# A change to a kernel

A Trainium2 kernel in raw Bass. Each change is traced through the code before it is run; then its result is given, and at the end why.

## The inputs

From the reference program:

~~~python
D_MODEL = 1024
BATCH = 1
SEQ = 2048
DEPTH = 2
DEC_BATCH = 8
DEC_SEQ = 4
PAST_LEN = 2048
PAGE_SIZE = 128
N_AB = (DEPTH + 1) // 2
N_C = DEPTH // 2
EPS = 1e-6
NEG_INF = -1e30
CHUNK = 64
A_HEADS = 8
A_KV_HEADS = 2
A_HEAD_DIM = 64
A_ROPE_DIM = A_HEAD_DIM // 4
ROPE_THETA = 500000.0
IDX_HEADS = 4
IDX_DIM = 64
IDX_ROPE_DIM = IDX_DIM // 4
TOPK_MAX = 256
Q_BLOCK = 128
A_WIDTH = A_HEADS * A_HEAD_DIM
A_KV_WIDTH = A_KV_HEADS * A_HEAD_DIM
IDX_Q_WIDTH = IDX_HEADS * IDX_DIM
B_HEADS = 4
B_QK_DIM = 64
B_V_DIM = 128
B_QK_WIDTH = B_HEADS * B_QK_DIM
B_WIDTH = B_HEADS * B_V_DIM
RET_THETA = 10000.0
C_QK_HEADS = 4
C_V_HEADS = 8
C_QK_DIM = 128
C_V_DIM = 128
C_QK_WIDTH = C_QK_HEADS * C_QK_DIM
C_WIDTH = C_V_HEADS * C_V_DIM
CONV_W = 4
C_CONV_DIM = 2 * C_QK_WIDTH + C_WIDTH
AB_SIZES = (A_WIDTH, A_KV_WIDTH, A_KV_WIDTH, IDX_Q_WIDTH, IDX_DIM, IDX_HEADS, A_WIDTH,
            B_QK_WIDTH, B_QK_WIDTH, B_WIDTH, B_WIDTH)
AB_IN = sum(AB_SIZES)
C_IN = sum(C_SIZES)
def setup_inputs(seed: int = 0) -> dict:
    key = jax.random.key(seed)
    ks = iter(jax.random.split(key, 24))
    def nrm(shape, scale):
        return scale * jax.random.normal(next(ks), shape, F32)
    n_pages = PAST_LEN // PAGE_SIZE
    n_pool = (DEC_BATCH * n_pages * 5) // 4
    page_table = jax.random.permutation(next(ks), n_pool)[:DEC_BATCH * n_pages]
    page_table = page_table.reshape(DEC_BATCH, n_pages).astype(jnp.int32)
    a_log = jnp.log(jax.random.uniform(next(ks), (N_C, C_V_HEADS), F32, 1.0, 16.0))
    dt = jnp.exp(jax.random.uniform(next(ks), (N_C, C_V_HEADS), F32, math.log(1e-3), math.log(1e-1)))
    dt_bias = dt + jnp.log(-jnp.expm1(-dt))
    return {
        'x_prompt': nrm((BATCH, SEQ, D_MODEL), 1.0),
        'x_sample': nrm((DEC_BATCH, DEC_SEQ, D_MODEL), 1.0),
        'cache_k': nrm((N_AB, n_pool, PAGE_SIZE, A_KV_HEADS, A_HEAD_DIM), 1.0),
        'cache_v': nrm((N_AB, n_pool, PAGE_SIZE, A_KV_HEADS, A_HEAD_DIM), 1.0),
        'cache_kidx': nrm((N_AB, n_pool, PAGE_SIZE, IDX_DIM), 1.0),
        'state_ret': nrm((N_AB, DEC_BATCH, B_HEADS, B_QK_DIM, B_V_DIM), 0.3),
        'state_gdn': nrm((N_C, DEC_BATCH, C_V_HEADS, C_QK_DIM, C_V_DIM), 0.1),
        'state_conv': nrm((N_C, DEC_BATCH, CONV_W - 1, C_CONV_DIM), 1.0),
        'page_table': page_table,
        'norm_w': 1.0 + nrm((DEPTH, D_MODEL), 0.02),
        'w_in_ab': nrm((N_AB, D_MODEL, AB_IN), D_MODEL ** -0.5),
        'w_out_ab': nrm((N_AB, AB_OUT, D_MODEL), AB_OUT ** -0.5),
        'gn_ret': 1.0 + nrm((N_AB, B_WIDTH), 0.02),
        'w_in_c': nrm((N_C, D_MODEL, C_IN), D_MODEL ** -0.5),
        'conv_w': nrm((N_C, CONV_W, C_CONV_DIM), CONV_W ** -0.5),
        'a_log': a_log,
        'dt_bias': dt_bias,
        'gdn_norm': 1.0 + nrm((N_C, C_V_DIM), 0.02),
        'w_out_c': nrm((N_C, C_WIDTH, D_MODEL), C_WIDTH ** -0.5),
        'final_norm': 1.0 + nrm((D_MODEL,), 0.02),
    }
def setup_inputs(seed=0):
    import zlib
    import numpy as np
    out = dict(_drawn_inputs(seed))
    spreads = {}
    factors = {'gn_ret': 5.357,
     'gdn_norm': 21.254,
     'final_norm': 8.0,
     'cache_k': 3.282,
     'cache_kidx': 2.733}
    for name, (base, spread) in spreads.items():
        noise = np.random.default_rng([zlib.crc32(name.encode()), seed]).standard_normal(out[name].shape)
        drawn = base * np.exp(spread * noise) if base else spread * noise
        out[name] = __import__('jax').numpy.asarray(drawn.astype(out[name].dtype))
    for name, factor in factors.items():
        out[name] = (out[name] * factor).astype(out[name].dtype)
    return out
~~~

## The kernel

This version passes the check below. Parts that the changes do not touch are left out, as marked.

~~~python
import concourse.bass as bass
from concourse import mybir
from contextlib import ExitStack
import numpy as np
FP = mybir.dt.float32
BF = mybir.dt.bfloat16
I32 = mybir.dt.int32
ALU = mybir.AluOpType
ACT = mybir.ActivationFunctionType
AX = mybir.AxisListType.X
ds = bass.ds
P = 128
D = 1024
KD = D // P
SEQ, DB, DT = 2048, 8, 4
NT = SEQ // P
ROWS = (NT + 1) * P
SR = DB * DT
# ... lines 19 to 27 left out
C_QB, C_KB, C_VB, C_ZB = 1604, 1860, 2116, 2628
# ... lines 29 to 32 left out
GROUPS = 4
GT = NT // GROUPS
# ... lines 35 to 39 left out
def constants():
# ... lines 41 to 44 left out
    half = HD // 4 // 2
# ... lines 46 to 53 left out
    half = 32
# ... lines 55 to 73 left out
def after(n):
    return n + START
def link_in(eng, sem):
    n = [0]
    def link(ins=None):
        n[0] += 1
        if ins is None:
            eng.sem_inc(sem, 1)
        else:
            ins.then_inc(sem, 1)
        eng.wait_ge(sem, n[0])
# ... lines 85 to 91 left out
        return pe.matmul(out, src, ident, start=True, stop=True)
    return pe.transpose(out, src, ident)
def layer0_project(nc, io, S, w_b):
    ctx = ExitStack()
    with ctx:
        def sb(name, shape, dt=FP):
            return ctx.enter_context(nc.sbuf_tensor(name, shape, dt))
# ... lines 99 to 103 left out
        ident = sb("ident0", [P, P])
# ... lines 105 to 142 left out
        def _(act):
# ... lines 144 to 151 left out
            def turned(t, s, q):
                act.wait_ge(S["hT_stored%d" % s], after(16 * q))
                act.wait_ge(S["m_ps"], after(NU * (t - 1)) if not isinstance(t, int) or t > 1 else after(0))
                for u in range(2):
                    act.wait_ge(S["xT_ps"], after(2 * t + u + 1))
                    for k in range(4):
                        c = 4 * u + k
                        ins = act.activation(hT[:, s, c, :], PT[u][:, k * P:(k + 1) * P], ACT.Copy,
                                             scale=nw0[:, c:c + 1])
# ... lines 161 to 244 left out
def layer0_mixers(nc, io, S, w_b):
    ctx = ExitStack()
    with ctx:
        def sb(name, shape, dt=FP):
            return ctx.enter_context(nc.sbuf_tensor(name, shape, dt))
# ... lines 250 to 256 left out
        ident = sb("ident", [P, P])
# ... lines 258 to 300 left out
        PO, PR = ps("PO"), ps("PR")
# ... lines 302 to 473 left out
        def _(dve):
            link, fresh = link_in(dve, S["dve_link"])
            def front(t, U, NK, last=None):
# ... lines 477 to 501 left out
                for a in range(2):
                    kv = kd[:, :, :].rearrange("p (c a) d -> p a c d", a=2)[:, a, :, a * HD:(a + 1) * HD]
                    src = pr[:, C_KB:C_KB + 256].rearrange("p (c a d) -> p a c d", a=2, d=HD)[:, a]
# ... lines 505 to 699 left out
NBLK = CC // P
# ... lines 701 to 736 left out
def layer0_samples(nc, io, S):
    ctx = ExitStack()
    with ctx:
        def sb(name, shape, dt=FP):
            return ctx.enter_context(nc.sbuf_tensor(name, shape, dt))
# ... lines 742 to 767 left out
        ident = sb("ident4", [P, P])
# ... lines 769 to 800 left out
        PO = [ps("SO0"), ps("SO1")]
# ... lines 802 to 1061 left out
        def _(dve):
# ... lines 1063 to 1084 left out
            for a in range(2):
                kv = kd.rearrange("p (c a) d -> p a c d", a=2)[:, a, :, a * HD:(a + 1) * HD]
                src = pr[:, C_KB:C_KB + 256].rearrange("p (c a d) -> p a c d", a=2, d=HD)[:, a]
# ... lines 1088 to 1095 left out
            for n in range(3):
                src = PO[0][:, n * P:(n + 1) * P].rearrange("p (r t) -> p r t", t=SR).unsqueeze(1)\
# ... lines 1098 to 1141 left out
            def tails(n, dst):
                for a in range(2):
                    lo = a * HD
                    src = PO[1][lo:lo + HD, n * SR + a * (SR // 2):n * SR + (a + 1) * (SR // 2)]
# ... lines 1146 to 1221 left out
def layer0_out_and_conv(nc, io, S, ab_all):
    ctx = ExitStack()
    with ctx:
        def sb(name, shape, dt=FP):
            return ctx.enter_context(nc.sbuf_tensor(name, shape, dt))
# ... lines 1227 to 1243 left out
        ident = sb("ident2", [P, P])
# ... lines 1245 to 1261 left out
        def _(sp):
# ... lines 1263 to 1284 left out
            def blocks(G, n):
                for b in range(NBLK):
                    u = NBLK * G + b
                    sp.wait_ge(S["crow_ready"], after(u + 1))
                    for s in range(n):
                        sp.dma_start(io["c_all"][ds((G * GT + s) * P, P), b * P:(b + 1) * P],
                                     crow[:, b % 2, s * P:(s + 1) * P]).then_inc(S["c_stored%d" % (b % 2)], 16)
# ... lines 1292 to 1314 left out
        def _(pe):
# ... lines 1316 to 1350 left out
            def blocks(G, n):
                N = n * P
                for b in range(NBLK + 2):
                    u = G * NBLK + b
                    if b < NBLK:
                        pe.wait_ge(S["raw_ready"], after(u - 1) if b >= 2 else after(G * NBLK))
                        for c in range(KD):
                            ins = pe.matmul(PB[b % 2][:, 0:N], w_c[:, c, b * P:(b + 1) * P], hT[:, c, 0:N],
                                            start=(c == 0), stop=(c == KD - 1))
                        ins.then_inc(S["blk_ps"], 1)
                    if b >= 2:
                        v = u - 2
                        pe.wait_ge(S["cv_ready"], after(v + 1))
                        if b >= 4:
                            pe.wait_ge(S["crow_ready"], after(v - 1))
                        elif b == 2:
                            pe.wait_ge(S["z_free"], after(3 * (G * GT + n)))
                        for s in range(n):
                            ins = pe.transpose(PA[b % 2][:, s * P:(s + 1) * P], cva[:, b % 2, s * P:(s + 1) * P],
                                               ident[:, :])
                        ins.then_inc(S["crow_ps"], 1)
# ... lines 1372 to 1407 left out
        def _(act):
            def z_gate(T, G):
                for n in range(2):
# ... lines 1411 to 1413 left out
                    act.activation(cvt[:, 0:512], PA[n][:, :], ACT.Tanh, scale=0.5).then_inc(S["zt_ready"], 1)
            def blocks(G, n):
                N = n * P
                act.wait_ge(S["z_free"], after(3 * (G * GT + n)))
                for b in range(NBLK):
                    u = G * NBLK + b
                    act.wait_ge(S["blk_ps"], after(u + 1))
                    act.wait_ge(S["tail_kept"], after(u - 1) if b >= 2 else after(G * NBLK))
                    act.wait_ge(S["cvh_ready"], after(u - 1) if b >= 2 else after(G * NBLK))
                    act.copy(raw[:, b % 2, 3:3 + N], PB[b % 2][:, 0:N]).then_inc(S["raw_ready"], 1)
                    if b:
                        tanh_and_rows(u - 1, b - 1, N)
                tanh_and_rows(G * NBLK + NBLK - 1, NBLK - 1, N)
# ... lines 1427 to 1440 left out
            def sub_front(T):
# ... lines 1442 to 1450 left out
                act.activation(hn[:, :], y1[:, :], ACT.Copy, scale=rstd).then_inc(S["hn2_ready"], 1)
            def sub_back(T, s):
                for u in range(2):
                    act.wait_ge(S["hT2_ps"], after(2 * T + u + 1))
                    for k in range(4):
                        c = 4 * u + k
                        ins = act.activation(hT[:, c, s * P:(s + 1) * P], PT[u][:, k * P:(k + 1) * P], ACT.Copy,
                                             scale=nw1[:, c:c + 1])
# ... lines 1459 to 1465 left out
            for q in range(4):
                act.wait_ge(S["cs_ps"], after(q + 1))
                act.copy(crw[0:3, q * 512:(q + 1) * 512], PT[0][0:3, :]).then_inc(S["cs_ready"], 1)
            group(GROUPS, 1)
            for q in range(4):
                act.wait_ge(S["cs_ps"], after(4 + q + 1))
                act.copy(crw[:, q * 512:(q + 1) * 512], PT[0][0:DB * 3, :]).then_inc(S["cs_ready"], 1)
        @block.vector
        def _(dve):
# ... lines 1475 to 1483 left out
            def z_gate(T):
# ... lines 1485 to 1495 left out
                dve.tensor_copy(ab_all[:, ds(T, 1), :], PA[0][:, 0:16].unsqueeze(1)).then_inc(S["z_free"], 1)
            def blocks(G, n, sample=False):
                N = n * P
# ... lines 1499 to 1543 left out
            def rows(G, u, b, N):
                dve.wait_ge(S["crow_ps"], after(u + 1))
                before = (16 * GT * (GROUPS * NBLK // 2) + 16 * (b // 2)) if N == P else 16 * GT * (G * (NBLK // 2) + b // 2)
                dve.wait_ge(S["c_stored%d" % (b % 2)], after(before))
                dve.tensor_copy(crow[:, b % 2, 0:N], PA[b % 2][:, 0:N]).then_inc(S["crow_ready"], 1)
# ... lines 1549 to 1579 left out
GH = 8
DELTA_TILES = NT + 1
SB = 32
# ... lines 1583 to 1586 left out
def delta_constants():
# ... lines 1588 to 1597 left out
    unit = np.zeros((P, 8, SB), f)
# ... lines 1599 to 1603 left out
def layer1_delta(nc, io, S, ab_all):
    ctx = ExitStack()
    with ctx:
        def sb(name, shape, dt=FP):
            return ctx.enter_context(nc.sbuf_tensor(name, shape, dt))
# ... lines 1609 to 1612 left out
        X = sb("X", [P, GH, P])
# ... lines 1614 to 1617 left out
        qkn = sb("qkn", [P, GH, P])
        qkT = sb("qkT", [P, 3, GH, P])
        QKD = sb("QKD", [P, 2, GH, P])
        XT = sb("XT", [P, 2, GH, P])
        kt = sb("kt", [P, 3, GH, P])
# ... lines 1623 to 1626 left out
        oT = sb("oT", [P, GH, P])
# ... lines 1628 to 1633 left out
        y2 = sb("y2", [P, D])
        yo = sb("yo", [P, D])
# ... lines 1636 to 1643 stand in the diff
        own = sb("own32_t", [P, P // SB])
        dm = sb("dmask_t", [P, 7, P])
        ident = sb("ident3", [P, P])
# ... lines 1647 to 1655 left out
        ekt = sb("ekt", [P, DELTA_TILES, GH])
# ... lines 1657 to 1669 left out
        L = [ps("RL0"), ps("RL1"), ps("RL2"), ps("RL3")]
# ... lines 1671 to 1674 left out
        def half(x, g):
            return x[:, 4 * g:4 * g + 4, :].rearrange("p h d -> p (h d)")
# ... lines 1677 to 1682 left out
        def live(t):
            return 0 <= t <= NT
        def prompt(t):
            return live(t) and t != SPOS
        def rows(t):
            return NT if t == SPOS else t if t < SPOS else t - 1
        def before(t):
            return t if t <= SPOS else t - 1
        def kslot(t):
            return 2 if t == SPOS else before(t) % 2
        @block.sync
        def _(sp):
            for dst_, src in ((ident[:, :], io["ident"]), (dm[:, :, :].rearrange("p a b -> p (a b)"), io["dmask"]),
# ... lines 1696 to 1701 left out
                sp.dma_start(dst_, src, allow_slow_non_contiguous=True).then_inc(S["c3_loaded"], 16)
            def qk_rows(t):
                sp.wait_ge(S["qkn_ready"], after(t))
                sp.dma_start(cqk[:, :], io["c_all"][rows(t) * P:(rows(t) + 1) * P, 0:D]).then_inc(S["cqk_loaded"], 16)
            def gc_rows(t):
                sp.wait_ge(S["dif_ready"], after(t))
                sp.dma_start(flat(gcb), io["gc_rows"][rows(t):rows(t) + 1, :].partition_broadcast(P),
                             allow_slow_non_contiguous=True).then_inc(S["gcb_loaded"], 16)
# ... lines 1710 to 1713 left out
            def gate_rows(t):
                sp.wait_ge(S["og_ready"], after(t))
                sp.dma_start(zgt[:, :], io["zg_all"][rows(t) * P:(rows(t) + 1) * P, :]).then_inc(S["zg3_loaded"], 16)
            def y1_rows(t):
                sp.wait_ge(S["y2_ready"], after(2 * t))
                sp.dma_start(y1t[:, :], io["y1_all"][rows(t) * P:(rows(t) + 1) * P, :]).then_inc(S["y13_loaded"], 16)
            def store(t):
                sp.wait_ge(S["yo_ready"], after(t + 1))
                sp.dma_start(io["y_all"][rows(t) * P:(rows(t) + 1) * P, :], yo[:, :]).then_inc(S["yo_stored"], 16)
# ... lines 1723 to 1735 left out
            qk_rows(0)
            sp.wait_ge(S["gcr_ready"], after(2))
            sp.dma_start(io["gc_rows"][0:NT, :].rearrange("t (h p) -> (t h) p", p=P), gcr[:, 0, :])\
              .then_inc(S["gcr_stored"], 16)
            sp.dma_start(io["gc_rows"][NT:NT + 1, :].rearrange("t (h p) -> (t h) p", p=P), gcr[0:GH, 1, :])\
              .then_inc(S["gcr_stored"], 16)
            sp.wait_ge(S["gcr_stored"], after(32))
            gc_rows(0)
# ... lines 1744 to 1749 stand in the diff
                        sp.wait_ge(S["sr_ps"], after(b - SGS + 1))
# ... lines 1751 to 1759 stand in the diff
                if t == 1:
                    for b in range(SGS):
                        state_in(b)
                if live(t - 2):
# ... lines 1764 to 1771 stand in the diff
            sp.dma_start(io["gdn_prompt"].rearrange("h d e -> d h e"), state[:, :, :]).then_inc(S["st_stored"], 16)
            store(NT)
# ... lines 1774 to 1778 left out
        def _(pe):
            def key_reads(t):
                pe.wait_ge(S["st_upd"], after(2 * before(t)))
                pe.wait_ge(S["o_ready"], after(2 * t))
                pe.wait_ge(S["qkT_ready"], after(2 * t + 2))
# ... lines 1784 to 1797 left out
            def level5_first(t):
                pe.wait_ge(S["x_ready"], after(t + 1))
                pe.wait_ge(S["MT_ready"], after(min(t + 2, NT + 1)))
                for lo in (0, 64):
                    for h in range(GH):
                        ins = pe.matmul(L[0][lo + 32:lo + 64, h * 32:(h + 1) * 32], MT[lo:lo + 32, t % 2, h, lo + 32:lo + 64],
                                        X[lo:lo + 32, h, lo:lo + 32], start=True, stop=True)
                ins.then_inc(S["p5_ps"], 1)
            def level5_second(t):
                pe.wait_ge(S["xt_ready"], after(2 * t + 2))
                pe.wait_ge(S["p5_sb"], after(before(t) + 1))
# ... lines 1809 to 1815 left out
            def level6_first(t):
                pe.wait_ge(S["x5_ready"], after(before(t) + 1))
# ... lines 1818 to 1820 left out
                ins.then_inc(S["p6_ps"], 1)
            def level6_second(t):
                pe.wait_ge(S["p6_sb"], after(before(t) + 1))
                pe.wait_ge(S["QKD_ready"], after(min(t + 2, NT + 1)))
# ... lines 1825 to 1828 left out
            def solved(t):
                if prompt(t):
                    pe.wait_ge(S["x6_ready"], after(before(t) + 1))
                else:
                    pe.wait_ge(S["qs_read"], after(2 * t + 2))
                pe.wait_ge(S["xt_ready"], after(2 * t + 2))
# ... lines 1835 to 1840 left out
            def state_update(t):
                pe.wait_ge(S["kt_ready"], after(t + 1))
                for g in range(2):
                    pe.wait_ge(S["vn_ready"], after(2 * t + g + 1))
                    for k in range(4):
                        h = 4 * g + k
                        ins = pe.matmul(C[g][:, k * P:(k + 1) * P], kt[:, kslot(t), h, :], vn[:, h, :], start=True, stop=True)
                    ins.then_inc(S["su_ps"], 1)
            def outputs(t):
                pe.wait_ge(S["QKD_ready"], after(t + 1))
                pe.wait_ge(S["vn_ready"], after(2 * t + 2))
                pe.wait_ge(S["qs_read"], after(2 * t + 2))
                for g in range(2):
                    if g and prompt(t):
                        pe.wait_ge(S["st_upd"], after(2 * before(t) + 1))
                    for k in range(4):
                        h = 4 * g + k
                        ins = pe.matmul(C[2 - 2 * g][:, k * P:(k + 1) * P], QKD[:, t % 2, h, :], vn[:, h, :], start=True,
                                        stop=True)
# ... lines 1860 to 1880 stand in the diff
                ins.then_inc(S["qk_ps"], 1)
            def turn_x(t):
                pe.wait_ge(S["x_ready"], after(t + 1))
                if live(t - 2):
                    pe.wait_ge(S["oT_ready"], after(2 * (t - 2) + 2))
                pe.wait_ge(S["qkT_ready"], after(2 * min(t + 2, NT + 1)))
                for g in range(2):
                    for k in range(4):
                        ins = pe.transpose(L[1 + g][:, k * P:(k + 1) * P], X[:, 4 * g + k, :], ident[:, :])
# ... lines 1890 to 1900 stand in the diff
                    pe.wait_ge(S["oT_ready"], after(2 * t + 2))
                    pe.wait_ge(S["y2_ready"], after(2 * t + n))
                for c in chunks:
                    ins = pe.matmul(PJ[:, :], oT[:, c, :], w_co[:, c, n * 512:(n + 1) * 512], start=(c == 0),
# ... lines 1905 to 1922 left out
            def sample_update(parts):
                for i in parts:
                    if i == 0:
                        pe.wait_ge(S["kt_ready"], after(SPOS + 1))
# ... lines 1927 to 1939 left out
            for r in range(2):
                pe.matmul(L[r][:, 0:NT * GH], dm[:, M_TRI + r, :], g_all[:, 0:NT, :].rearrange("p t h -> p (t h)"),
                          start=True, stop=True)
                pe.matmul(L[r][:, NT * GH:(NT + 1) * GH], dm[:, M_TRI_S + r, :], g_all[:, NT, :], start=True, stop=True)\
                  .then_inc(S["gc_ps"], 1)
            pe.wait_ge(S["gc_sb"], after(1))
            pe.transpose(L[2][:, 0:P], g_all[:, 0:NT, :].rearrange("p t h -> p (t h)"), ident[:, :]).then_inc(S["gcr_ps"], 1)
            pe.transpose(L[3][0:GH, 0:P], g_all[:, NT, :], ident[:, :]).then_inc(S["gcr_ps"], 1)
            pe.wait_ge(S["gcr_ready"], after(2))
            pe.wait_ge(S["gl_sb"], after(1))
            for t in range(-2, NT + 2):
                if prompt(t):
                    key_reads(t)
                    query_reads(t, 0)
                if t == SPOS:
# ... lines 1955 to 1986 stand in the diff
                    project(t - 1, 1, range(0, 4))
                if t == SPOS:
                    sample_update(range(2, 4))
                if prompt(t + 1):
# ... lines 1991 to 1993 left out
                if prompt(t + 1):
# ... lines 1995 to 2002 left out
        def _(act):
            def squares(t):
                act.wait_ge(S["y2_ready"], after(2 * t + 2))
                act.wait_ge(S["fr_ready"], after(t))
# ... lines 2007 to 2013 stand in the diff
                act.wait_ge(S["u5_ps"], after(before(t)))
                act.wait_ge(S["p5_ps"], after(before(t) + 1))
                for lo in (32, 96):
                    ins = act.copy(flat(P5[lo:lo + 32, :, :]), L[0][lo:lo + 32, 0:256])
                ins.then_inc(S["p5_sb"], 1)
            def level6_first(t):
                act.wait_ge(S["u6_ps"], after(before(t)))
                act.wait_ge(S["p6_ps"], after(before(t) + 1))
                act.copy(flat(P6[64:128, :, :]), L[2][64:128, :]).then_inc(S["p6_sb"], 1)
            def level6_second(t):
                act.wait_ge(S["u6_ps"], after(before(t) + 1))
                act.activation(XT[0:64, t % 2, :, 64:128], L[3][0:64, :].rearrange("p (h d) -> p h d", d=64), ACT.Copy,
                               scale=-1.0).then_inc(S["x6_ready"], 1)
            def query_reads(t, g):
                act.wait_ge(S["qs_ps"], after(2 * before(t) + g + 1))
                act.wait_ge(S["o_ready"], after(2 * t))
                for k in range(4):
                    h = 4 * g + k
                    ins = act.activation(qsd[:, h, :], C[2][:, k * P:(k + 1) * P], ACT.Copy, scale=egc[:, rows(t), h:h + 1])
                ins.then_inc(S["qs_read"], 1)
            def sample_query_reads():
                act.wait_ge(S["o_ready"], after(2 * SPOS))
                for g in range(2):
                    act.wait_ge(S["ks_ps"], after(2 * SPOS + g + 1))
                    act.copy(half(qsd[0:SR], g), C[g][SR:2 * SR, :]).then_inc(S["qs_read"], 1)
            def decays(t):
                act.wait_ge(S["dif_ready"], after(t + 1))
                act.activation(flat(dec), flat(dec), ACT.Exp).then_inc(S["dec_ready"], 1)
            def solved(t):
                act.wait_ge(S["o_ps"], after(2 * t))
                for g in range(2):
                    act.wait_ge(S["vn_ps"], after(2 * t + g + 1))
                    act.copy(half(vn, g), C[g][:, :]).then_inc(S["vn_ready"], 1)
# ... lines 2047 to 2053 stand in the diff
                for q in range(4):
                    ins = act.copy(Cc[32 * q:32 * q + 32, :, :], MT[32 * q:32 * q + 32, t % 2, :, 32 * q:32 * q + 32])
                ins.then_inc(S["cc_ready"], 1)
# ... lines 2057 to 2059 left out
                act.activation(sq[:, :], flat(o[:, :, :]), ACT.Square).then_inc(S["o_sq"], 1)
            def turned_o(t):
# ... lines 2062 to 2072 stand in the diff
                        act.wait_ge(S["vn_ps"], after(2 * SPOS + 2))
                    if i == 1:
# ... lines 2075 to 2077 left out
                    act.activation(flat(vnm[i % 2][0:SR]), flat(vn[0:SR]), ACT.Copy, scale=bsel[0:SR, b:b + 1])\
# ... lines 2079 to 2082 left out
            act.activation(lg16[:, :, :], lg16[:, :, :], ACT.Exp, scale=-1.0).then_inc(S["pre_a"], 1)
# ... lines 2084 to 2086 left out
            act.copy(gcr[:, 0, :], L[2][:, 0:P]).then_inc(S["gcr_ready"], 1)
            act.copy(gcr[0:GH, 1, :], L[3][0:GH, 0:P]).then_inc(S["gcr_ready"], 1)
            act.wait_ge(S["gl_sb"], after(1))
# ... lines 2090 to 2125 stand in the diff
        @block.vector
        def _(dve):
            link, fresh = link_in(dve, S["dve_link"])
            def residues(t):
                dve.wait_ge(S["cv_loaded"], after(16 * (t + 1)))
                n = P if prompt(t) else SR
                for g in range(2):
                    dve.wait_ge(S["ks_ps"], after(2 * t + g + 1))
                    for k in range(4):
                        h = 4 * g + k
                        ins = dve.scalar_tensor_tensor(R[0:n, h, :], C[g][0:n, k * P:(k + 1) * P], negc[0:n, rows(t), h:h + 1],
                                                       cv[0:n, h, :], ALU.mult, ALU.add)
                    ins.then_inc(S["R_ready"], 1)
            def qk_sums(t):
                dve.wait_ge(S["qk_sq"], after(t + 1))
                dve.wait_ge(S["qk_rs"], after(t))
                dve.tensor_reduce(ss8, sq[:, :].rearrange("p (h d) -> p h d", d=P), AX, ALU.add)\
                   .then_inc(S["qk_ss"], 1)
            def exponents(t):
                dve.wait_ge(S["gcb_loaded"], after(16 * (t + 1)))
                dve.wait_ge(S["QKD_ready"], after(t))
                m = M_NEG if prompt(t) else M_NEG_S
                for h in range(GH):
                    ins = dve.scalar_tensor_tensor(dec[:, h, :], gcb[:, h, :], gcl[:, rows(t), h:h + 1], dm[:, m, :],
                                                   ALU.subtract, ALU.min)
                ins.then_inc(S["dif_ready"], 1)
            def normed(t):
                dve.wait_ge(S["qk_rs"], after(t + 1))
                dve.wait_ge(S["kt_ready"], after(t))
                dve.wait_ge(S["qkT_ps"], after(2 * t))
                dve.tensor_tensor(qkn[:, :, :], cqk[:, :].rearrange("p (h d) -> p h d", d=P), col(rs8),
                                  ALU.mult).then_inc(S["qkn_ready"], 1)
# ... lines 2158 to 2170 left out
            def level5(t):
                dve.wait_ge(S["xt_ready"], after(2 * t + 2))
                dve.wait_ge(S["u5_ps"], after(before(t) + 1))
                for lo in (0, 64):
                    mid = lo + 32
                    dve.tensor_scalar(XT[lo:mid, t % 2, :, mid:mid + 32],
                                      L[1][lo:mid, 0:256].rearrange("p (h d) -> p h d", d=32), -1.0, None, ALU.mult)
                    ins = dve.tensor_scalar(X[mid:mid + 32, :, lo:mid],
                                            L[1][mid:mid + 32, 0:256].rearrange("p (h d) -> p h d", d=32), -1.0, None,
                                            ALU.mult)
                ins.then_inc(S["x5_ready"], 1)
            def state_update(t):
                dve.wait_ge(S["qs_ps"], after(2 * before(t) + 2))
                for g in range(2):
                    dve.wait_ge(S["su_ps"], after(2 * before(t) + g + 1))
                    dve.wait_ge(S["st_upd"], after(2 * before(t)))
# ... lines 2187 to 2191 left out
            def key_products(t):
                dve.wait_ge(S["dec_ready"], after(t + 1))
                dve.wait_ge(S["kk_ps"], after(t + 1))
                kk = bank(L[0]).unsqueeze(2).to_broadcast([P, 4, 2, P])
                dve.tensor_tensor(MT[:, t % 2].rearrange("p (q r) d -> p q r d", r=2), kk,
                                  dec.rearrange("p (q r) d -> p q r d", r=2), ALU.mult).then_inc(S["MT_ready"], 1)
            def query_products(t):
                dve.wait_ge(S["qk_ps"], after(t + 1))
                qk = bank(L[3]).unsqueeze(2).to_broadcast([P, 4, 2, P])
                dve.tensor_tensor(QKD[:, t % 2].rearrange("p (q r) d -> p q r d", r=2), qk,
                                  dec.rearrange("p (q r) d -> p q r d", r=2), ALU.mult).then_inc(S["QKD_ready"], 1)
            def outputs(t):
                for g in range(2):
# ... lines 2205 to 2207 left out
                    if prompt(t):
                        dve.tensor_tensor(half(o, g), half(qsd, g), C[2 - 2 * g][:, :], ALU.add).then_inc(S["o_ready"], 1)
                    else:
                        for k in range(4):
                            h = 4 * g + k
                            ins = dve.scalar_tensor_tensor(o[0:SR, h, :], qsd[0:SR, h, :], egc[0:SR, rows(t), h:h + 1],
                                                           C[2 - 2 * g][0:SR, k * P:(k + 1) * P], ALU.mult, ALU.add)
# ... lines 2215 to 2228 stand in the diff
                dve.tensor_reduce(os8, sq[:, :].rearrange("p (h d) -> p h d", d=P), AX, ALU.add)\
                   .then_inc(S["os_ready"], 1)
# ... lines 2231 to 2235 left out
            def sample_queries():
                dve.wait_ge(S["qkT_ready"], after(2 * SPOS + 2))
                dve.wait_ge(S["qkm_zero"], after(1))
                for b in range(DB):
                    for r in range(2):
                        lo = SR * r + b * DT
                        ins = dve.tensor_copy(qkm[:, b, :, lo:lo + DT],
                                              qkT[:, SPOS % 3, 4 - 4 * r:8 - 4 * r, b * DT:(b + 1) * DT])
                ins.then_inc(S["qkm_ready"], 1)
            def sample_decays():
                dve.wait_ge(S["ekt_ready"], after(1))
# ... lines 2247 to 2252 left out
            def sample_update(parts):
                for i in parts:
# ... lines 2255 to 2258 left out
                    for g in range(2):
                        u = 2 * i + g
                        dve.wait_ge(S["sgu_ps"], after(u + 1))
                        for k in range(4):
                            h = 4 * g + k
                            ins = dve.scalar_tensor_tensor(sg[:, b % SGS, h, :], sg[:, b % SGS, h, :], eglb[:, b, h:h + 1],
# ... lines 2265 to 2278 stand in the diff
                        ins.then_inc(S["xs_ready"], 1)
            dve.memset(nhalf[:, :], -0.5).then_inc(S["const3_ready"], 1)
# ... lines 2281 to 2283 left out
            dt_b = dtb[:, :].unsqueeze(1).to_broadcast([P, DELTA_TILES, GH])
# ... lines 2285 to 2289 left out
            dve.scalar_tensor_tensor(g_all[:, :, :], sp16[:, :, 0:GH], -1.0,
                                     alog[:, :].unsqueeze(1).to_broadcast([P, DELTA_TILES, GH]), ALU.mult, ALU.mult)\
               .then_inc(S["g_ready"], 1)
            dve.wait_ge(S["gc_ps"], after(2))
            gc = L[0][:, 0:DELTA_TILES * GH].rearrange("p (t h) -> p t h", h=GH)
            gl = L[1][:, 0:DELTA_TILES * GH].rearrange("p (t h) -> p t h", h=GH)
            dve.tensor_copy(g_all[:, :, :], gc).then_inc(S["gc_sb"], 1)
            link(dve.tensor_tensor(gcl[:, :, :], sp16[:, :, GH:16], gc, ALU.add))
            dve.tensor_copy(egl[:, :, :], gl)
# ... lines 2299 to 2341 stand in the diff
                    sample_queries()
                if live(t - 1):
# ... lines 2344 to 2348 left out
        def _(pool):
# ... lines 2350 to 2355 left out
            def rstd_qk(t):
                pool.wait_ge(S["qk_ss"], after(t + 1))
                pool.wait_ge(S["qkn_ready"], after(t))
                link(pool.tensor_scalar(rs8, ss8, EPS, None, ALU.add))
                link(pool.tensor_tensor(rs8, rs8, nhalf[:, :], ALU.pow))
                pool.tensor_tensor(rs8, rs8, qks[:, :], ALU.mult).then_inc(S["qk_rs"], 1)
            def rstd_o(t):
                pool.wait_ge(S["os_ready"], after(t + 1))
# ... lines 2364 to 2422 stand in the diff
    with ctx:
        most = max(len(n.split()) for n in (PROJECT_SIGNALS, LAYER0_SIGNALS, SAMPLES_SIGNALS, CONV_SIGNALS, DELTA_SIGNALS))
# ... lines 2425 to 2442 left out
def kernel(**inputs):
# ... lines 2444 to 2473 left out
    own = tok[None] // DT == np.arange(DB)[:, None]
# ... lines 2475 to 2499 left out
~~~

## The check

Each version is built for the chip and then run in the instruction-level simulator with its race detector on. The run must end, and the outputs must be finite and agree with the reference within bounds. A version can fail by a data race, a semaphore race, a deadlock, NaN or inf, wrong values, a read of memory that it has not written, or a refusal by the build. The simulator fills memory that was never written with NaN and refuses most reads of bytes that still belong to an earlier tile.

## Change 1, to the kernel above

~~~diff
--- before.py
+++ after.py
@@ -1636,8 +1636,8 @@
         sq = sb("sq3", [P, D])
         sqy = sb("sqy", [P, D], BF)
         Cc = sb("Cc", [P, GH, 32])
-        T = sb("T", [P, SB, SB])
-        Xs = sb("Xs", [P, 8, SB])
+        T = sb("T", [P, 2, SB, SB])
+        Xs = sb("Xs", [P, 2, 8, SB])
         xtmp = sb("xtmp", [P, 8, SB])
         Y = sb("Y", [P, SB, GH])
         unit = sb("unit32_t", [P, 8, SB])
@@ -1744,6 +1744,8 @@
             v_rows(0)
             gate_rows(0)
             y1_rows(0)
+            gc_rows(1)
+            qk_rows(1)
             for t in range(-2, NT + 2):
                 if t == SPOS:
                     for b in range(SGS, DB):
@@ -1751,9 +1753,6 @@
                         state_in(b)
                 if live(t) and live(t + 1):
                     v_rows(t + 1)
-                if live(t + 2) and live(t + 3):
-                    gc_rows(t + 3)
-                    qk_rows(t + 3)
                 if t == -2:
                     for c in range(KD):
                         sp.dma_start(w_co[:, c, :], io["w_out_c"][c * P:(c + 1) * P, :]).then_inc(S["w3_loaded"], 16)
@@ -1764,8 +1763,12 @@
                     store(t - 2)
                 if t == SPOS:
                     sample_states()
+                if live(t + 4):
+                    gc_rows(t + 4)
                 if live(t) and live(t + 1):
                     gate_rows(t + 1)
+                if live(t + 4):
+                    qk_rows(t + 4)
                 if live(t - 1) and live(t):
                     y1_rows(t)
             sp.wait_ge(S["st_upd"], after(2 * NT))
@@ -1860,21 +1863,22 @@
                     ins.then_inc(S["o_ps"], 1)
             def turn_qk(t):
                 pe.wait_ge(S["qkn_ready"], after(t + 1))
-                if live(t - 2):
-                    pe.wait_ge(S["x6_ready"], after(before(t - 2) + (1 if prompt(t - 2) else 0)))
+                if live(t - 1):
+                    pe.wait_ge(S["x5_ready"], after(before(t - 1) + (1 if prompt(t - 1) else 0)))
+                    pe.wait_ge(S["xt_ready"], after(2 * (t - 1) + 2))
                 for g in range(2):
                     for k in range(4):
-                        ins = pe.transpose(L[2 + g][:, k * P:(k + 1) * P], qkn[:, 4 * g + k, :], ident[:, :])
+                        ins = pe.transpose(L[g][:, k * P:(k + 1) * P], qkn[:, 4 * g + k, :], ident[:, :])
                     ins.then_inc(S["qkT_ps"], 1)
             def key_products(t):
                 pe.wait_ge(S["qkT_ready"], after(2 * t + 2))
-                if live(t - 3):
-                    pe.wait_ge(S["oT_ready"], after(2 * (t - 3) + 1))
                 for k in range(4):
                     ins = pe.matmul(L[0][:, k * P:(k + 1) * P], qkT[:, t % 3, 4 + k, :], qkT[:, t % 3, 4 + k, :], start=True,
                                     stop=True)
                 ins.then_inc(S["kk_ps"], 1)
             def query_products(t):
+                if live(t - 3):
+                    pe.wait_ge(S["oT_ready"], after(2 * (t - 3) + 2))
                 for k in range(4):
                     ins = pe.matmul(L[3][:, k * P:(k + 1) * P], qkT[:, t % 3, 4 + k, :], qkT[:, t % 3, k, :], start=True,
                                     stop=True)
@@ -1890,11 +1894,12 @@
                     ins.then_inc(S["xt_ps"], 1)
             def turn_o(t):
                 pe.wait_ge(S["og_ready"], after(t + 1))
-                if live(t + 2):
-                    pe.wait_ge(S["x5_ready"], after(before(t + 2)))
+                pe.wait_ge(S["p6_sb"], after(before(min(t + 3, NT + 1)) if live(t + 1) else NT))
+                pe.wait_ge(S["x6_ready"], after(min(before(t + 2), NT)))
+                pe.wait_ge(S["QKD_ready"], after(min(t + 3, NT + 1)))
                 for g in range(2):
                     for k in range(4):
-                        ins = pe.transpose(L[g][:, k * P:(k + 1) * P], o[:, 4 * g + k, :], ident[:, :])
+                        ins = pe.transpose(L[2 + g][:, k * P:(k + 1) * P], o[:, 4 * g + k, :], ident[:, :])
                     ins.then_inc(S["oT_ps"], 1)
             def project(t, n, chunks):
                 if chunks[0] == 0:
@@ -1955,32 +1960,32 @@
                     sample_reads(range(0, 5))
                 if prompt(t):
                     level6_second(t)
+                if live(t + 2):
+                    turn_qk(t + 2)
                 if live(t - 1):
                     turn_o(t - 1)
+                if live(t + 2):
+                    key_products(t + 2)
+                if live(t - 1):
                     if t == 1:
                         pe.wait_ge(S["w3_loaded"], after(16 * KD))
                         pe.wait_ge(S["egl_read"], after(1))
                     project(t - 1, 0, range(KD))
                 if t == SPOS:
                     sample_reads(range(5, DB))
-                if live(t + 2):
-                    turn_qk(t + 2)
                 if live(t):
                     solved(t)
                 if prompt(t):
                     query_reads(t, 1)
-                if live(t + 2):
-                    key_products(t + 2)
-                if prompt(t):
                     state_update(t)
                 if live(t + 1):
                     turn_x(t + 1)
                 if live(t):
                     outputs(t)
+                if prompt(t + 1):
+                    level5_first(t + 1)
                 if live(t + 2):
                     query_products(t + 2)
-                if prompt(t + 1):
-                    level5_first(t + 1)
                 if t == SPOS:
                     sample_update(range(0, 2))
                 if live(t - 1):
@@ -2007,7 +2012,7 @@
                 act.activation(sqy[:, :], y2[:, :], ACT.Square, accum_out=fst[:, 0:1]).then_inc(S["fs_ready"], 1)
             def qk_squares(t):
                 act.wait_ge(S["cqk_loaded"], after(16 * (t + 1)))
-                act.wait_ge(S["os_ready"], after(max(t - 2, 0)))
+                act.wait_ge(S["os_ready"], after(max(t - 3, 0)))
                 act.wait_ge(S["qk_ss"], after(t))
                 act.activation(sq[:, :], cqk[:, :], ACT.Square).then_inc(S["qk_sq"], 1)
             def level5(t):
@@ -2047,7 +2052,7 @@
             def turned_qk(t):
                 for g in range(2):
                     act.wait_ge(S["qkT_ps"], after(2 * t + g + 1))
-                    act.copy(half(qkT[:, t % 3], g), L[2 + g][:, :]).then_inc(S["qkT_ready"], 1)
+                    act.copy(half(qkT[:, t % 3], g), L[g][:, :]).then_inc(S["qkT_ready"], 1)
             def blocks(t):
                 act.wait_ge(S["MT_ready"], after(t + 1))
                 act.wait_ge(S["T_ready"], after(t))
@@ -2062,11 +2067,18 @@
                 act.wait_ge(S["y2_ps"], after(2 * t))
                 for g in range(2):
                     act.wait_ge(S["oT_ps"], after(2 * t + g + 1))
-                    act.copy(half(oT, g), L[g][:, :]).then_inc(S["oT_ready"], 1)
+                    act.copy(half(oT, g), L[2 + g][:, :]).then_inc(S["oT_ready"], 1)
             def turned_x(t):
                 for g in range(2):
                     act.wait_ge(S["xt_ps"], after(2 * t + g + 1))
                     act.copy(half(XT[:, t % 2], g), L[1 + g][:, :]).then_inc(S["xt_ready"], 1)
+            def scaled_keys(t):
+                act.wait_ge(S["qkn_ready"], after(t + 1))
+                if prompt(t):
+                    act.wait_ge(S["su_ps"], after(2 * max(before(t) - 1, 0)))
+                for h in range(GH):
+                    ins = act.activation(kt[:, kslot(t), h, :], qkn[:, 4 + h // 2, :], ACT.Copy, scale=ekt[:, rows(t), h:h + 1])
+                ins.then_inc(S["kt_ready"], 1)
             def sample_masks():
                 for i, b in enumerate(SG_ORDER):
                     if i == 0:
@@ -2090,36 +2102,41 @@
             act.activation(egc[:, :, :], g_all[:, :, :], ACT.Exp).then_inc(S["egc_ready"], 1)
             act.activation(ekt[:, :, :], ekt[:, :, :], ACT.Exp)
             act.activation(egl[:, :, :], egl[:, :, :], ACT.Exp).then_inc(S["ekt_ready"], 1)
+            act.wait_ge(S["ekt_ready"], after(1))
+            qk_squares(0)
+            decays(0)
             for t in range(-2, NT + 2):
                 if live(t - 2):
                     squares(t - 2)
-                if live(t + 2):
-                    qk_squares(t + 2)
                 if prompt(t):
                     query_reads(t, 0)
                     level6_second(t)
-                if live(t - 1):
-                    turned_o(t - 1)
-                if live(t + 2):
-                    decays(t + 2)
                 if t == SPOS:
                     sample_query_reads()
                 if live(t + 2):
                     turned_qk(t + 2)
+                if live(t - 1):
+                    turned_o(t - 1)
+                if live(t + 2):
+                    blocks(t + 2)
                 if live(t):
                     solved(t)
                 if prompt(t):
                     query_reads(t, 1)
-                if live(t + 2):
-                    blocks(t + 2)
                 if live(t + 1):
                     turned_x(t + 1)
                 if prompt(t + 1):
                     level5(t + 1)
+                if live(t + 3):
+                    qk_squares(t + 3)
+                if live(t + 2):
+                    scaled_keys(t + 2)
                 if live(t):
                     out_squares(t)
                 if t == SPOS:
                     sample_masks()
+                if live(t + 3):
+                    decays(t + 3)
                 if prompt(t + 1):
                     level6_first(t + 1)
             squares(NT)
@@ -2215,14 +2232,22 @@
                         ins.then_inc(S["o_ready"], 1)
             def turn_blocks(t):
                 dve.wait_ge(S["cc_ready"], after(t + 1))
-                dve.wait_ge(S["xs_ready"], after(t))
+                dve.wait_ge(S["xs_ready"], after(max(t - 1, 0)))
                 src = Cc[:, :, :].rearrange("p h i -> p i h").unsqueeze(2).to_broadcast([P, SB, 4, GH])
-                dve.transpose(T[:, :, :].rearrange("p i j -> p (i j)"), src).then_inc(S["T_ready"], 1)
+                dve.transpose(T[:, t % 2].rearrange("p i j -> p (i j)"), src).then_inc(S["T_ready"], 1)
             def turn_back(t):
                 dve.wait_ge(S["xs_ready"], after(t + 1))
                 dve.wait_ge(S["x_ready"], after(t))
-                dve.transpose(Y[:, :, :].rearrange("p c h -> p (c h)"), Xs[:, :, :].rearrange("p c i -> p (c i)"))\
+                dve.transpose(Y[:, :, :].rearrange("p c h -> p (c h)"), Xs[:, t % 2].rearrange("p c i -> p (c i)"))\
                    .then_inc(S["Y_ready"], 1)
+            def spread(t):
+                dve.wait_ge(S["Y_ready"], after(t + 1))
+                dve.wait_ge(S["p6_ps"], after(before(t)))
+                dve.wait_ge(S["xt_ps"], after(2 * t))
+                dve.tensor_tensor(X[:, :, :].rearrange("p h (b c) -> p h b c", c=SB),
+                                  Y[:, :, :].rearrange("p c h -> p h c").unsqueeze(2).to_broadcast([P, GH, P // SB, SB]),
+                                  own[:, :].unsqueeze(1).unsqueeze(3).to_broadcast([P, GH, P // SB, SB]), ALU.mult)\
+                   .then_inc(S["x_ready"], 1)
             def out_sums(t):
                 dve.wait_ge(S["o_sq"], after(t + 1))
                 dve.wait_ge(S["or_ready"], after(t))
@@ -2265,14 +2290,15 @@
                                                            C[(u + 1) % 3][:, k * P:(k + 1) * P], ALU.mult, ALU.add)
                         ins.then_inc(S["sg_upd"], 1)
             def solve(t):
-                link(dve.tensor_copy(Xs[:, :, :], unit[:, :, :]))
+                link(dve.tensor_copy(Xs[:, t % 2], unit[:, :, :]))
                 dve.wait_ge(S["T_ready"], after(t + 1))
                 for j in range(SB - 1):
                     n, cl = SB - 1 - j, j // 4 + 1
                     link(dve.tensor_tensor(
-                        xtmp[:, 0:cl, 0:n], T[:, j + 1:SB, j].unsqueeze(1).to_broadcast([P, cl, n]),
-                        Xs[:, 0:cl, j:j + 1].to_broadcast([P, cl, n]), ALU.mult))
-                    ins = dve.tensor_tensor(Xs[:, 0:cl, j + 1:SB], Xs[:, 0:cl, j + 1:SB], xtmp[:, 0:cl, 0:n], ALU.subtract)
+                        xtmp[:, 0:cl, 0:n], T[:, t % 2, j + 1:SB, j].unsqueeze(1).to_broadcast([P, cl, n]),
+                        Xs[:, t % 2, 0:cl, j:j + 1].to_broadcast([P, cl, n]), ALU.mult))
+                    ins = dve.tensor_tensor(Xs[:, t % 2, 0:cl, j + 1:SB], Xs[:, t % 2, 0:cl, j + 1:SB], xtmp[:, 0:cl, 0:n],
+                                            ALU.subtract)
                     if j < SB - 2:
                         link(ins)
                     else:
@@ -2299,43 +2325,50 @@
             dve.scalar_tensor_tensor(ekt[:, :, :], gcl[:, :, :], -1.0, gl, ALU.mult, ALU.add).then_inc(S["gl_sb"], 1)
             dve.wait_ge(S["egc_ready"], after(1))
             dve.tensor_scalar(negc[:, :, :], egc[:, :, :], -1.0, None, ALU.mult)
+            qk_sums(0)
+            exponents(0)
+            normed(0)
             for t in range(-2, NT + 2):
                 if live(t):
                     residues(t)
-                    if live(t + 1):
-                        turn_back(t + 1)
                 if live(t + 2):
-                    qk_sums(t + 2)
-                    exponents(t + 2)
-                    normed(t + 2)
+                    key_products(t + 2)
+                    turn_blocks(t + 2)
+                if t == -2:
+                    query_products(0)
+                    qk_sums(1)
+                    exponents(1)
+                    normed(1)
+                    solve(0)
                 if live(t - 2):
                     final(t - 2)
                 if live(t - 1):
                     add_half(t - 1, 0)
-                if live(t + 2):
-                    key_products(t + 2)
+                if live(t + 1):
+                    turn_back(t + 1)
+                    spread(t + 1)
                 if prompt(t):
                     state_update(t)
-                if t == -1:
-                    turn_back(0)
-                if live(t + 2):
-                    turn_blocks(t + 2)
-                if t == -2:
-                    solve(0)
                 if t == -1:
                     sample_decays()
                 if t == 0:
                     sample_decay_columns()
+                if live(t + 3) and t > -2:
+                    qk_sums(t + 3)
                 if live(t):
                     outputs(t)
-                if live(t + 2):
+                if live(t + 2) and t > -2:
                     query_products(t + 2)
+                if live(t + 3) and t > -2:
+                    exponents(t + 3)
                 if live(t):
                     out_sums(t)
+                if prompt(t + 1):
+                    level5(t + 1)
+                if live(t + 3) and t > -2:
+                    normed(t + 3)
                 if t == SPOS:
                     sample_update(range(0, 4))
-                if prompt(t + 1):
-                    level5(t + 1)
                 if live(t):
                     gated(t)
                 if t == SPOS - 1:
@@ -2364,59 +2397,39 @@
                 pool.wait_ge(S["og_ready"], after(t))
                 link(pool.tensor_scalar(or8, os8, 1.0 / P, EPS, ALU.mult, ALU.add))
                 pool.tensor_tensor(or8, or8, nhalf[:, :], ALU.pow).then_inc(S["or_ready"], 1)
-            def scaled_keys(t):
-                pool.wait_ge(S["qkn_ready"], after(t + 1))
-                pool.wait_ge(S["ekt_ready"], after(1))
-                if prompt(t):
-                    pool.wait_ge(S["su_ps"], after(2 * max(before(t) - 1, 0)))
-                for g in range(2):
-                    ins = pool.tensor_tensor(
-                        kt[:, kslot(t), 4 * g:4 * g + 4, :].rearrange("p (q r) d -> p q r d", r=2),
-                        qkn[:, 4 + 2 * g:6 + 2 * g, :].unsqueeze(2).to_broadcast([P, 2, 2, P]),
-                        ekt[:, rows(t), 4 * g:4 * g + 4].rearrange("p (q r) -> p q r", r=2).unsqueeze(3)
-                        .to_broadcast([P, 2, 2, P]), ALU.mult)
-                ins.then_inc(S["kt_ready"], 1)
             def solve(t, first, end):
                 if first == 0:
-                    pool.wait_ge(S["Y_ready"], after(t))
-                    link(pool.tensor_copy(Xs[:, :, :], unit[:, :, :]))
+                    pool.wait_ge(S["Y_ready"], after(max(t - 1, 0)))
+                    link(pool.tensor_copy(Xs[:, t % 2], unit[:, :, :]))
                     pool.wait_ge(S["T_ready"], after(t + 1))
                 for j in range(first, end):
                     n, cl = SB - 1 - j, j // 4 + 1
                     link(pool.tensor_tensor(
-                        xtmp[:, 0:cl, 0:n], T[:, j + 1:SB, j].unsqueeze(1).to_broadcast([P, cl, n]),
-                        Xs[:, 0:cl, j:j + 1].to_broadcast([P, cl, n]), ALU.mult))
-                    ins = pool.tensor_tensor(Xs[:, 0:cl, j + 1:SB], Xs[:, 0:cl, j + 1:SB], xtmp[:, 0:cl, 0:n], ALU.subtract)
+                        xtmp[:, 0:cl, 0:n], T[:, t % 2, j + 1:SB, j].unsqueeze(1).to_broadcast([P, cl, n]),
+                        Xs[:, t % 2, 0:cl, j:j + 1].to_broadcast([P, cl, n]), ALU.mult))
+                    ins = pool.tensor_tensor(Xs[:, t % 2, 0:cl, j + 1:SB], Xs[:, t % 2, 0:cl, j + 1:SB], xtmp[:, 0:cl, 0:n],
+                                             ALU.subtract)
                     if j < SB - 2:
                         link(ins)
                     else:
                         ins.then_inc(S["xs_ready"], 1)
-            def spread(t):
-                pool.wait_ge(S["Y_ready"], after(t + 1))
-                pool.wait_ge(S["p6_ps"], after(before(t)))
-                pool.wait_ge(S["xt_ps"], after(2 * t))
-                pool.tensor_tensor(X.rearrange("p h (b c) -> p h b c", c=SB),
-                                   Y[:, :, :].rearrange("p c h -> p h c").unsqueeze(2).to_broadcast([P, GH, P // SB, SB]),
-                                   own[:, :].unsqueeze(1).unsqueeze(3).to_broadcast([P, GH, P // SB, SB]), ALU.mult)\
-                    .then_inc(S["x_ready"], 1)
             pool.memset(qkm[:, :, :, :], 0.0).then_inc(S["qkm_zero"], 1)
             pool.wait_ge(S["const3_ready"], after(1))
             pool.wait_ge(S["c3_loaded"], after(16 * 9))
+            rstd_qk(0)
+            rstd_qk(1)
+            pool.wait_ge(S["xs_ready"], after(1))
             for t in range(-2, NT + 2):
-                if live(t + 2):
-                    rstd_qk(t + 2)
-                if live(t + 1):
-                    spread(t + 1)
                 if live(t - 2):
                     rstd_y(t - 2)
-                if live(t + 2):
-                    scaled_keys(t + 2)
                 if live(t + 2) and t > -2:
-                    solve(t + 2, 0, 16)
+                    solve(t + 2, 0, 20)
+                if live(t + 3) and t > -2:
+                    rstd_qk(t + 3)
                 if live(t):
                     rstd_o(t)
                 if live(t + 2) and t > -2:
-                    solve(t + 2, 16, SB - 1)
+                    solve(t + 2, 20, SB - 1)
             rstd_y(NT)
 def hybrid_step(nc, io):
     ctx = ExitStack()
~~~

### Trace

1. The diff, hunk by hunk.
 - `T` and `Xs` gain a two-slot dimension.
 - SP: `gc_rows(1)` and `qk_rows(1)` move before the loop. The later ones become `t + 4`, split around `gate_rows`.
 - PE `turn_qk`: banks L[2], L[3] become L[0], L[1]. Its wait changes from `x6_ready` for tile t-2 to `x5_ready` and `xt_ready` for tile t-1.
 - PE `key_products` loses its `oT_ready` wait, and `query_products` gains one.
 - PE `turn_o`: L[0], L[1] become L[2], L[3], with waits on `p6_sb`, `x6_ready` and `QKD_ready`.
 - PE loop: `turn_qk(t + 2)` and `key_products(t + 2)` come earlier, and `level5_first(t + 1)` goes before `query_products(t + 2)`.
 - ACT: `qk_squares` waits on another `os_ready` count. The bank names follow PE. `scaled_keys` arrives from Pool. The loop is reordered, with tile 0 primed before it.
 - DVE: `turn_blocks`, `turn_back` and `solve` use slot `t % 2`. `spread` arrives from Pool. The loop is reordered and primed.
 - Pool: loses `scaled_keys` and `spread`. It primes `rstd_qk(0)` and `rstd_qk(1)`, waits on `xs_ready`, and splits `solve` at 20.

2. Space. `T` grows by 32·32·4 = 4096 bytes per partition and `Xs` by 8·32·4 = 1024, so 5120 in all. Most allocations of this phase are left out, so no total can be formed. This stays a small open risk.

3. `solve` slots. Pool `solve(1)` writes Xs slot 1, while DVE `solve(0)` uses slot 0. Both use `xtmp`, and both increment `xs_ready`. Pool's `pool.wait_ge(S["xs_ready"], after(1))` before the loop orders them. Pool `solve(2)` rewrites Xs slot 0 after `Y_ready` reaches after(1), which is `turn_back(0)`, its last reader. `turn_blocks(2)` rewrites T slot 0 after `xs_ready` after(1), so `solve(0)` has finished with it. These accesses close.

4. `spread` on DVE. At trip t, `turn_back(t + 1)` waits for `xs_ready` after(t+2), which is Pool's `solve(t + 1)` from trip t-1. `spread(t + 1)` waits for its own `Y_ready`, so the DVE read-after-write is covered by a semaphore, as the Trainium skill's VectorE page requires. The old X readers are covered by `p6_ps` after(before(t+1)) and `xt_ps` after(2(t+1)). PE issues both in trip t-1. `X` and `Y` start at partition 0 and each operand has three free dimensions. This closes.

5. `scaled_keys` on ACT. It reads `qkn` after `qkn_ready`, and `ekt` after ACT's own `act.wait_ge(S["ekt_ready"], after(1))` before the loop. The scale is a [P, 1] column, which the ScalarE page allows. `normed(t)` waits for `kt_ready` after(t) before rewriting `qkn`. Slot reuse of `kt` waits for `su_ps`. This closes.

6. Priming. `qk_squares(0)`, `qk_sums(0)`, `rstd_qk(0)` and `normed(0)` form a chain with no cycle. SP's `gc_rows(1)` needs `dif_ready` after(1), made by `exponents(0)`, and `qk_rows(1)` needs `qkn_ready` after(1), made by `normed(0)`. `exponents(1)` waits for `QKD_ready` after(1), and `query_products(0)` stands just before it on DVE.

7. PE trip t = -2. `turn_qk(0)` tests `live(-1)`, which is false, so it waits only for `qkn_ready`. `key_products(0)` follows. `live(t + 1)` is `live(-1)`, so there is no `turn_x`. `query_products(0)` runs with `live(-3)` false. DVE then makes MT, T and QKD for tile 0 and goes on to `qk_sums(1)`, `exponents(1)`, `normed(1)` and `solve(0)`. ACT supplies `qk_squares(1)`, `scaled_keys(0)` and `decays(1)`. This trip can finish.

8. PE trip t = -1. `prompt(-1)` is false and `live(-2)` is false, so the first tile work of the trip is `turn_qk(1)`. Inside it, with its own t = 1, `if live(t - 1)` is `live(0)`, true. It waits for
 `pe.wait_ge(S["x5_ready"], after(before(t - 1) + (1 if prompt(t - 1) else 0)))`
 and
 `pe.wait_ge(S["xt_ready"], after(2 * (t - 1) + 2))`.
 The second is `xt_ready` >= after(2). Who raises `xt_ready` to after(2)? ACT's `turned_x(0)`, called as `turned_x(t + 1)` in its trip -1, after `xt_ps` reaches after(1) and after(2). PE's `turn_x(0)` raises `xt_ps`, called as `turn_x(t + 1)` in PE trip -1. In the new loop that call stands after `turn_qk(t + 2)`, `turn_o`, `key_products(t + 2)`, `solved` and `state_update`. So PE waits for an increment that depends on an instruction behind it in its own stream.

9. Could `turn_x(0)` be issued earlier? In trip -2 its guard `live(t + 1)` is false. It also needs `x_ready` after(1), from `spread(0)`, which DVE calls in trip -1. The lines before the PE loop are printed from the `gc_ps` matmuls on and hold no `turn_x`. The few left out before them precede even `g_all` being transformed, so no tile's X exists there.

10. The `x5_ready` wait says the same if tile 0 is a prompt tile. It wants after(1), from DVE `level5(0)`, which waits for `xt_ready` after(2) and `u5_ps` after(1). The first is the blocked count of step 8. Were SPOS equal to 0, whose value is not printed, this wait would be after(0), but the `xt_ready` wait would still need after(2). The result does not depend on SPOS.

11. Does `after` weaken the count? `after(n)` is `n + START`, and ACT and PE use the same offset, so after(2) is two real `xt_ready` increments. DVE's `level5(0)` uses the same after(2) to mean both halves of XT for tile 0, which confirms the numbering.

12. A middle trip, t = 5, assuming live prompt tiles. `turn_qk(7)` waits for `xt_ready` after(14), which is `turned_x(6)`. PE issues `turn_x(6)` later in trip 5. The misalignment is thus in every trip. The work of trip t-1 ended with tile t, or `turn_qk`'s own index minus 2.

13. `turn_o`. In trip t it is called with t-1. `p6_sb` is then wanted at after(before(t+2)), which counts prompt tiles through t+1. ACT copies `p6_sb` for tile t+1 in `level6_first(t + 1)`, at the end of trip t and after `turned_o(t - 1)`, and that one needs `turn_o(t - 1)`. When tile t+1 is a prompt tile, this is a second cycle. It is not reached, because the first stops PE in trip -1. The `QKD_ready` wait, after(min(t+2, NT+1)), is met by trip t-1 and closes.

14. What do the other engines do meanwhile? DVE trip -1 reaches `key_products(1)` and waits for `kk_ps` after(2), which PE issues after `turn_qk(1)`. It therefore never even reaches `spread(0)`. ACT waits in `turned_qk(1)` for `qkT_ps` after(3). Every engine involved stands behind the PE wait.

15. Weighing. The SBUF sum is open but unformed. The moved buffers and the new DVE and ACT work are ordered before the stop. The cycle at PE `turn_qk(1)` is certain on every schedule and is met first, ahead of the one in `turn_o`. The forecast is a deadlock in the first live trips of the delta phase.

Verdict before the run: it deadlocks (chance of passing: 3 in 100).

### Result

The version deadlocked.

~~~text
DeadlockException: Deadlock detected!
simulate(): machine quiescent with 20 timeline(s) still parked — deadlock:
  core 0 I-16045: parked on SemWait { wait: SyncWait { sync_type: semaphore, id: 111, ant_name: Some("signal11"), wait_mode: sem_ge_imm, wait_value: Some(4), wait_reg: None }, receive_overhead_ns: 0 }
  core 0 I-16308: parked on SemWait { wait: SyncWait { sync_type: semaphore, id: 175, ant_name: Some("signal75"), wait_mode: sem_ge_imm, wait_value: Some(2), wait_reg: None }, receive_overhead_ns: 12 }
  core 0 I-19450: parked on SemWait { wait: SyncWait { sync_type: semaphore, id: 144, ant_name: Some("signal44"), wait_mode: sem_ge_imm, wait_value: Some(4), wait_reg: None }, receive_overhead_ns: 8 }
  core 0 I-20758: parked on SemWait { wait: SyncWait { sync_type: semaphore, id: 127, ant_name: Some("signal27"), wait_mode: sem_ge_imm, wait_value: Some(3), wait_reg: None }, receive_overhead_ns: 7 }
  core 0 I-22336: parked on SemWait { wait: SyncWait { sync_type: semaphore, id: 103, ant_name: Some("signal3"), wait_mode: sem_ge_imm, wait_value: Some(3), wait_reg: None }, receive_overhead_ns: 35 }
[cut]
~~~

## Trying a fix

Steps 8, 10 and 13 found it. With START likely 1, signal75 at 2 fits PE's x5_ready after(1); signal44 at 4 is ACT's qkT_ps after(3), signal27 at 3 DVE's kk_ps after(2). Other timelines are cut. Tile t-2 is the needed one; p6_sb counts one too many.

~~~diff
--- before.py
+++ after.py
@@ -1864,7 +1864,7 @@
             def turn_qk(t):
                 pe.wait_ge(S["qkn_ready"], after(t + 1))
-                if live(t - 1):
-                    pe.wait_ge(S["x5_ready"], after(before(t - 1) + (1 if prompt(t - 1) else 0)))
-                    pe.wait_ge(S["xt_ready"], after(2 * (t - 1) + 2))
+                if live(t - 2):
+                    pe.wait_ge(S["x5_ready"], after(before(t - 2) + (1 if prompt(t - 2) else 0)))
+                    pe.wait_ge(S["xt_ready"], after(2 * (t - 2) + 2))
                 for g in range(2):
                     for k in range(4):
@@ -1895,5 +1895,5 @@
             def turn_o(t):
                 pe.wait_ge(S["og_ready"], after(t + 1))
-                pe.wait_ge(S["p6_sb"], after(before(min(t + 3, NT + 1)) if live(t + 1) else NT))
+                pe.wait_ge(S["p6_sb"], after(min(before(t + 2), NT)))
                 pe.wait_ge(S["x6_ready"], after(min(before(t + 2), NT)))
                 pe.wait_ge(S["QKD_ready"], after(min(t + 3, NT + 1)))
@@ -2112,10 +2112,10 @@
                     query_reads(t, 0)
                     level6_second(t)
-                if t == SPOS:
-                    sample_query_reads()
                 if live(t + 2):
                     turned_qk(t + 2)
                 if live(t - 1):
                     turned_o(t - 1)
+                if t == SPOS:
+                    sample_query_reads()
                 if live(t + 2):
                     blocks(t + 2)
@@ -2364,10 +2364,10 @@
                 if live(t):
                     out_sums(t)
+                if t == SPOS:
+                    sample_update(range(0, 4))
                 if prompt(t + 1):
                     level5(t + 1)
                 if live(t + 3) and t > -2:
                     normed(t + 3)
-                if t == SPOS:
-                    sample_update(range(0, 4))
                 if live(t):
                     gated(t)
~~~

Both PE waits now name work of the previous trip, which still frees L[0] to L[2]; `turn_o`'s unchanged `x6_ready` and `QKD_ready` waits free L[3]. Two cycles at SPOS, likely from left-out lines, are mended too: ACT's sample_query_reads stood before the turned_qk that PE needs before its last sample_reads, and DVE's level5 before the sample_update that frees PE's C banks. Left-out waits, such as those in out_squares, and the 5120 added bytes remain risks; passing is somewhat likelier than not. Chance of passing: 66 in 100.

The patched version passed the check.

The passing run confirms that hunk 1 clears the stop in trip t = -1 and that the four hunks together finish; the patched version was not run on a chip. The patch cures the fault, and keeps the new banks and the early `turn_qk`. At SPOS it gives up `level5` and `normed` ahead of `sample_update`, and `sample_query_reads` ahead of `turned_qk`. The sentence "Other timelines are cut" passes over two printed lines: with START likely 1, signal11 at 4 fits SP's `dif_ready` after(3) in `gc_rows(3)`, and signal3 at 3 fits Pool's `T_ready` after(2) in `solve(1)`. Both stand behind the PE stop. Hunks 2 to 4 were not tested alone, and the last two rest partly on left-out lines.

## Why change 1 failed

The rule comes from the code: a wait whose count needs, directly or through other engines, an instruction that stands behind it in its own in-order stream is never met. Before the change `turn_qk(t + 2)` waited for `x6_ready` of tile t, whose PE work, `level6_second(t)`, stood earlier in the same trip. A chip would hang too (not run); the Trainium skill's page on debugging hangs lists an unsatisfiable set of semaphore waits as a usual cause.

The trace in hindsight. The trace's forecast was right. Step 8 decided it, with the `xt_ready` count; if tile 0 is a prompt tile, PE parks one line earlier, at the `x5_ready` wait that step 10 covers.

Step 12 is false in "The misalignment is thus in every trip": in trip -2 `live(-1)` is false, and past t = NT - 2 no `turn_qk` is called.

Step 13's second cycle is real in the code (not run). The patched version lacks it, since hunk 2 lowers `p6_sb` to tile t in trip t.

The trace missed two likely cycles at SPOS. `sample_query_reads()` stood before `turned_qk`, while PE's `sample_reads(range(5, DB))` follows `key_products(t + 2)`; hunk 3 moves it. DVE's `level5(t + 1)` stood before `sample_update(range(0, 4))`, while PE calls its own `sample_update` first; hunk 4 restores the earlier order.

Step 4 is false for trip -1 in "which is Pool's `solve(t + 1)`": there `turn_back(0)` waits for `solve(0)`, which DVE itself issued in trip -2.

Step 4's `p6_ps` claim and step 9's account of early lines rest on left-out lines. The space doubt was settled before the fix: change 1 was built and run, so the 5120 bytes were no remaining risk to the patch.

To carry over. When a call is moved in an unrolled pipeline or its wait is retargeted, follow the wanted count back, through the other engines, to every instruction of the waiting engine's own stream that it needs. Check that each is issued before the wait, in the first live trip, in a middle trip and in the trips with special cases such as SPOS.
